# A change to a kernel

A Trainium2 kernel in raw Bass. Each change is traced through the code before it is run; then its result is given, and at the end why.

## The inputs

From the reference program:

~~~python
D_MODEL = 1024
BATCH = 1
SEQ = 1024
DEPTH = 2
DEC_BATCH = 8
DEC_SEQ = 4
PAST_LEN = 4096
PAGE_SIZE = 128
N_MIXERS = 2
N_ATTN_LAYERS = (DEPTH + 1) // 2
N_MLSTM_LAYERS = DEPTH // 2
N_META = 16
EPS = 1e-6
ATT_HEADS = 16
ATT_KV_HEADS = 4
ATT_GROUP = ATT_HEADS // ATT_KV_HEADS
ATT_HEAD_DIM = D_MODEL // ATT_HEADS
WINDOW = 128
ATT_BLOCK = 128
NUM_BUCKETS = 32
MAX_DISTANCE = 128
ML_HEADS = 4
ML_DK = (D_MODEL // 2) // ML_HEADS
ML_DV = D_MODEL // ML_HEADS
ML_CHUNK = 64
GATE_SOFTCAP = 15.0
D_FF = 4 * D_MODEL
kernel_name = "hybrid_swa_sink_mlstm_decoder_step"
~~~

The reference program's inputs, by name, type and shape:

~~~text
x_prompt: float32 [1, 1024, 1024]
x_sample: float32 [8, 4, 1024]
cache_k: float32 [1, 8, 128, 4, 64]
cache_v: float32 [1, 8, 128, 4, 64]
state_C: float32 [1, 8, 4, 128, 256]
state_n: float32 [1, 8, 4, 128]
state_m: float32 [1, 8, 4]
meta_tokens: float32 [16, 1024]
rel_table: float32 [32, 16]
norm_mix: float32 [2, 1024]
norm_mlp: float32 [2, 1024]
attn_w_qkv: float32 [1, 1024, 1536]
attn_q_norm: float32 [1, 64]
attn_k_norm: float32 [1, 64]
attn_sinks: float32 [1, 16]
attn_w_o: float32 [1, 1024, 1024]
mlstm_w_in: float32 [1, 1024, 3072]
mlstm_w_gate: float32 [1, 1024, 8]
mlstm_b_gate: float32 [1, 8]
mlstm_out_norm: float32 [1, 1024]
mlstm_w_out: float32 [1, 1024, 1024]
mlp_w_up: float32 [2, 1024, 4096]
mlp_w_down: float32 [2, 4096, 1024]
~~~

## The kernel

This version passes the check below. Parts that the changes do not touch are left out, as marked.

~~~python
from contextlib import ExitStack
import numpy as np
import concourse.bass as bass
from concourse import mybir
F32 = mybir.dt.float32
F32R = mybir.dt.float32r
ACT = mybir.ActivationFunctionType
ALU = mybir.AluOpType
AX = mybir.AxisListType.X
P = 128
D = 1024
KC = D // P
# ... lines 13 to 15 left out
NBLK = SEQ // BLK
# ... lines 17 to 25 left out
QH, KH, HD, WIN = 16, 4, 64, 128
# ... lines 27 to 32 left out
BUCKETS, MAX_DISTANCE = 32, 128
LINE = 384
# ... lines 35 to 97 left out
def bucket_constant():
    out = np.zeros((BUCKETS + 1, LINE), np.float32)
    exact = BUCKETS // 2
    for e in range(LINE):
# ... lines 102 to 122 left out
def build(nc, a, out, scratch):
    with ExitStack() as ctx:
# ... lines 125 to 171 left out
        bias = at("bias", R0 + 8608 + 9216, [P, QH, 2 * BLK])
# ... lines 173 to 179 left out
        sinks = at("sinks", at_c + 160, [P, QH])
        nsinks = at("nsinks", at_c + 224, [P, QH])
# ... lines 182 to 188 left out
        ps = ctx.enter_context(nc.psum_tensor("ps", [P, 8, 512], F32))
# ... lines 190 to 200 left out
        gains_t, gains_ready = sem("gains_t"), sem("gains_ready")
# ... lines 202 to 208 left out
        norm_ln, norm_rstd = sem("norm_ln"), sem("norm_rstd")
# ... lines 210 to 241 left out
        def split_hi_static(act, u):
            if u == 1:
                act.wait_ge(k0_in, 16)
            if u < U_END:
                split_hi(act, u % 4, (u // 2) % 2, u % 2, is_down(u), raw_target(u // 2) if u != 1 else None,
                         outs_through(u - 4) if u >= 4 else None)
        def split_lo_static(dve, u):
            if u < U_END:
                split_lo(dve, u % 4, (u // 2) % 2, u % 2, is_down(u), u + 1)
# ... lines 251 to 255 left out
        def chunk_mms(slot, k, kc, cols, bank, hi, lo, k_of, start, stop, w=TG):
# ... lines 257 to 291 left out
                last = chunk_mms(u % 4, k, 8, slice(0, P), out_banks(n), hi, lo, k, k == 0, k == KC - 1, w)
            last.then_inc(out_ready, 1)
        SQ_ACT = 6
        def sq_base(m):
            return SQ_ACT + KC * (m - 1)
        def acc_base(m):
            return TILES + (KC - 1) * (m - 1)
        def part_base(m):
            return KC * (m + 2)
        def norm_cols(m):
            return slice(0, COL_M if m == 3 else TP)
        def norm_hi_act(act, m, f, x, h_hi):
            t = norm_cols(m)
            nc.scalar.activation(h_hi[:, f, t], x[:, f, t], ACT.Copy,
                                 scale=gains[:, gain_of[m], f:f + 1]).then_inc(norm_hi, 1)
        def norm_act(act, m, f, x, h_hi):
            norm_hi_act(act, m, f, x, h_hi)
            norm_sq_act(act, m, f, x)
        def norm_sq_act(act, m, f, x):
            t = norm_cols(m)
            if f >= 2:
                act.wait_ge(norm_acc, acc_base(m) + max(1, f - 2))
            nc.scalar.activation(sq[f % 2][:, t], x[:, f, t], ACT.Square).then_inc(norm_sq, 1)
        def norm_lo_dve(dve, m, f, x, h_hi, h_lo):
            dve.wait_ge(norm_hi, part_base(m) + f + 1)
            t = norm_cols(m)
            nc.vector.scalar_tensor_tensor(out=h_lo[:, f, t], in0=x[:, f, t], scalar=gains[:, gain_of[m], f:f + 1],
                                           in1=h_hi[:, f, t].bitcast(F32), op0=ALU.mult, op1=ALU.subtract
                                           ).then_inc(norm_lo, 1)
        def norm_acc_dve(dve, m, f):
            dve.wait_ge(norm_sq, sq_base(m) + f + 1)
            if f >= 2:
                dve.wait_ge(norm_acc, acc_base(m) + f - 1)
            first = sq[0] if f == 1 else acc
            t = norm_cols(m)
            nc.vector.tensor_tensor(acc[:, t], first[:, t], sq[f % 2][:, t], ALU.add).then_inc(norm_acc, 1)
        def norm_bank(m, g):
            if g < 2 or m == 0:
                return 6 + g % 2
            return out_banks(N_IN) + 1 if m == 2 else out_banks((N_MLP0, N_MLP1)[m // 2] - 1)
        def norm_pe(pe, m, g):
            pe.wait_ge(norm_acc, acc_base(m + 1) if m else (3, 6, TILES)[g])
            if g == 2 and m == 0:
                pe.wait_ge(norm_ln, 1)
            elif g == 2 and m != 2:
                pe.wait_ge(out_free, (N_MLP0, N_MLP1)[m // 2])
            w = TG1 if m == 3 else TG
            nc.tensor.matmul(ps[:, norm_bank(m, g), 0:w], ones, (acc if m else diag)[:, g * w:g * w + w],
                             start=True, stop=True).then_inc(norm_summed, 1)
        def first_rstd_act(act, g):
            act.wait_ge(norm_summed, g + 1)
            nc.scalar.activation(rstd[:, g, :], ps[:, 6 + g % 2, 0:TG], ACT.Ln, scale=1.0 / D, bias=eps[:, 0:1]
                                 ).then_inc(norm_ln, 1)
            act.wait_ge(norm_ln, g + 1)
            nc.scalar.activation(rstd[:, g, :], rstd[:, g, :], ACT.Exp, scale=-0.5).then_inc(norm_rstd, 1)
        def norm_rstd_act(act, m):
            r, w = (rstd1(), TG1) if m == 3 else (rstd[:, :, :], TG)
            for g in range(3):
                act.wait_ge(norm_summed, 3 * m + g + 1)
                nc.scalar.activation(r[:, g, :], ps[:, norm_bank(m, g), 0:w], ACT.Ln, scale=1.0 / D,
                                     bias=eps[:, 0:1]).then_inc(norm_ln, 1)
            act.wait_ge(norm_ln, 3 * m + 3)
            nc.scalar.activation(r, r, ACT.Exp, scale=-0.5).then_inc(norm_rstd, 1)
        def times_rstd(dst, n, scale=1.0, rows=slice(0, P), w=TG):
            r = rstd[rows, :, :] if w == TG else rstd1(rows)
            nc.vector.scalar_tensor_tensor(out=dst, in0=ps[rows, out_banks(n):out_banks(n) + 3, 0:w], scalar=scale,
                                           in1=r, op0=ALU.mult, op1=ALU.mult
                                           ).then_inc(out_free, 1)
        def x_rows(c):
            return BLK if c < NBLK else LAST
        small = [(head_ones, a["const"][:, CONST_COLS:CONST_ALL])]
        for half in range(2):
            small += [(qk_gain[HD * half:HD * half + HD, 0:1], a["attn_q_norm"].rearrange("a d -> d a")),
                      (qk_gain[HD * half:HD * half + HD, 1:2], a["attn_k_norm"].rearrange("a d -> d a"))]
        for s in range(4):
            gp, ip = divmod(s, 2)
            small += [(sinks[:, 4 * s:4 * s + 4].rearrange("p (a b) -> p a b", a=2),
                       bass.AP(a["attn_sinks"].tensor, 8 * gp + 2 * ip, [[0, P], [4, 2], [1, 2]]))]
        def tok(c):
            return x_tok[:, c, :] if c < NBLK else x_tok_8[0:LAST, :]
# ... lines 372 to 379 stand in the diff
            t = slice(c0 * P, min(c1 * P, TP))
            sp.wait_ge(x_by_act, c1)
            sp.wait_ge(x_by_dve, c1)
            sp.dma_start(scratch["x0"][:, :, t], x[:, :, t]).then_inc(x_saved, 16)
        def x_tile_wait(eng, c):
            eng.wait_ge(x_in[c], 16 if c < NBLK else 32)
        turn_banks = ((6, 7), (1, 2), (4, 5), (6, 7), (1, 2), (4, 5), (6, 7), (2, 5), (6, 7))
        turn_free = {3: ((x_by_act, 1), (x_by_dve, 1)), 4: ((x_by_act, 2), (x_by_dve, 2)),
                     5: ((x_by_act, 3), (x_by_dve, 3)), 6: ((x_by_act, 4), (x_by_dve, 4)),
                     7: ((x_by_dve, 5), (x_by_dve, 6)), 8: ((x_by_act, 7), (x_by_dve, 7))}
        def turn_x_pe(pe, c):
            x_tile_wait(pe, c)
            n = x_rows(c)
            for half in range(2):
                if c in turn_free:
                    taken, count = turn_free[c][half]
                    pe.wait_ge(taken, count)
                for f in range(4):
                    last = nc.tensor.transpose(ps[:, turn_banks[c][half], f * P:f * P + n],
                                               tok(c)[:, (4 * half + f) * P:(4 * half + f + 1) * P], ident[0:n, 0:n])
                last.then_inc(xt_ready, 1)
        def take_x(eng, c, half):
            n = x_rows(c)
            eng.wait_ge(xt_ready, 2 * c + half + 1)
            src = ps[:, turn_banks[c][half], :].rearrange("p (f n) -> p f n", f=4)[:, :, 0:n]
            return x[:, 4 * half:4 * half + 4, c * P:c * P + n], src
        def take_x_act(act, c):
            o, i = take_x(act, c, 0)
            nc.scalar.activation(o, i, ACT.Copy).then_inc(x_by_act, 1)
        def take_x_dve(dve, c):
            o, i = take_x(dve, c, 1)
            nc.vector.tensor_copy(o, i).then_inc(x_by_dve, 1)
        def squares_x_act(act, c):
            x_tile_wait(act, c)
            if c:
                act.wait_ge(norm_sq, c)
            n = x_rows(c)
            nc.scalar.activation(squares[0:n, :], tok(c), ACT.Square, accum_out=ssq[0:n, c:c + 1]).then_inc(norm_sq, 1)
        def squares_x_dve(dve, c):
            n = x_rows(c)
            nc.vector.tensor_tensor_reduce(out=tok(c), in0=tok(c), in1=tok(c), scale=1.0, scalar=0.0, op0=ALU.mult,
                                           op1=ALU.add, accum_out=ssq[0:n, c:c + 1]).then_inc(x_by_dve, 1)
        def diag_pool(pool):
            for c in range(TILES):
                n = x_rows(c)
                if c < SQ_ACT:
                    pool.wait_ge(norm_sq, c + 1)
                else:
                    pool.wait_ge(x_by_dve, TILES + c - SQ_ACT + 1)
                if c == NBLK:
                    pool.wait_ge(norm_acc, NBLK)
                elif c == 0:
                    pool.wait_ge(ident_in, 16)
                    pool.wait_ge(rel_one, 2)
                nc.gpsimd.tensor_tensor(diag[0:n, c * P:c * P + n], ident[0:n, 0:n],
                                        ssq[0:n, c:c + 1].to_broadcast([n, n]), ALU.mult).then_inc(norm_acc, 1)
        GROUP_TILES = (3, 6, TILES)
        def first_hi_act(act, g):
            c = slice(g * TG, g * TG + TG)
            for f in range(KC):
                if f % 4 == 0:
                    act.wait_ge((x_by_act, x_by_dve)[f // 4], GROUP_TILES[g])
                nc.scalar.activation(h_hi[:, f, c], x[:, f, c], ACT.Copy, scale=gains[:, gain_of[0], f:f + 1]
                                     ).then_inc(norm_hi, 1)
        def first_lo_dve(dve, g):
            c = slice(g * TG, g * TG + TG)
            for f in range(KC):
                dve.wait_ge(norm_hi, KC * g + f + 1)
                nc.vector.scalar_tensor_tensor(out=h_lo[:, f, c], in0=x[:, f, c], scalar=gains[:, gain_of[0], f:f + 1],
                                               in1=h_hi[:, f, c].bitcast(F32), op0=ALU.mult, op1=ALU.subtract
                                               ).then_inc(norm_lo, 1)
        def first_group_pe(pe, u, g, sides=None, between=None):
            pe.wait_ge(w_lo_ready, u + 1)
            c = slice(g * TG, group_end(g, TG))
            o = ps[:, out_banks(u) + g, 0:c.stop - c.start]
            for k in range(KC):
                if u == 0:
                    pe.wait_ge(norm_hi, KC * g + k + 1)
                if sides:
                    sides(k)
                for i, w in enumerate((w_hi, w_lo)):
                    nc.tensor.matmul(o, w_block(w, u % 4, k, 8, slice(0, P)), h_hi[:, k, c],
                                     start=k == 0 and i == 0, stop=False)
            if between is not None:
                turn_x_pe(pe, between)
            for k in range(KC):
                if u == 0:
                    pe.wait_ge(norm_lo, KC * g + k + 1)
                last = nc.tensor.matmul(o, w_block(w_hi, u % 4, k, 8, slice(0, P)), h_lo[:, k, c],
                                        start=False, stop=k == KC - 1)
            if g == 2:
                last.then_inc(out_ready, 1)
            elif u == 0:
                last.then_inc(first_done, 1)
        def gains_pe(pe):
            pe.wait_ge(gains_in, 48)
            nc.tensor.transpose(ps[:, 3, 0:5 * KC], gain_rows[:, :], ident[0:5 * KC, 0:5 * KC]
                                ).then_inc(gains_t, 1)
# ... lines 478 to 494 stand in the diff
            first_group_pe(pe, 0, 1, between=8)
            first_group_pe(pe, 1, 1)
            pe.wait_ge(x_by_act, TILES)
            norm_pe(pe, 0, 0)
            first_group_pe(pe, 0, 2)
            pe.wait_ge(x_by_dve, TILES)
            first_group_pe(pe, 1, 2)
            norm_pe(pe, 0, 1)
# ... lines 503 to 509 stand in the diff
            first_group_pe(pe, 2, 2, lambda k: first_sides_pe(pe, KC + k))
        def first_sides_pe(pe, k):
            if k == 3:
                qkv_side_pe(pe, 0, 0)
            elif k == 6:
                pe.wait_ge(line_c, 1)
                qkv_side_pe(pe, 0, 1)
            elif k == KC + 1:
                qkv_side_pe(pe, 0, 2)
            elif k in (KC + 3, KC + 5, KC + 7):
                qkv_side_pe(pe, 1, (k - KC - 3) // 2)
        def first_units_act(act):
# ... lines 522 to 529 stand in the diff
            for c in (3, 4, 5):
                take_x_act(act, c)
            first_hi_act(act, 1)
            take_x_act(act, 6)
            take_x_act(act, 7)
            squares_x_act(act, 1)
            squares_x_act(act, 2)
            take_x_act(act, 8)
            first_hi_act(act, 2)
            split_hi_static(act, 2)
            first_rstd_act(act, 0)
            for c in (3, 4, 5):
                squares_x_act(act, c)
            first_rstd_act(act, 1)
            first_rstd_act(act, 2)
        def first_drain_dve(dve, g):
            dve.wait_ge(norm_rstd, g + 1)
            if g < 2:
                dve.wait_ge(first_done, g + 1)
            else:
                dve.wait_ge(out_ready, 1)
            nc.vector.scalar_tensor_tensor(out=vT[:, g * TG:g * TG + TG], in0=ps[:, g, 0:TG], scalar=1.0,
                                           in1=rstd[:, g, :], op0=ALU.mult, op1=ALU.mult
                                           ).then_inc(first_free if g < 2 else out_free, 1)
        def first_units_dve(dve):
            take_x_dve(dve, 0)
            take_x_dve(dve, 1)
# ... lines 557 to 564 stand in the diff
            for c in (3, 4, 5):
                take_x_dve(dve, c)
            first_lo_dve(dve, 1)
            for c in (6, 7, 8):
                take_x_dve(dve, c)
            first_lo_dve(dve, 2)
            split_lo_static(dve, 2)
            first_drain_dve(dve, 0)
            for c in (6, 7, 8):
                squares_x_dve(dve, c)
            dve.wait_ge(const_in, 16 * len(small))
            nc.vector.tensor_scalar(nsinks[:, :], sinks[:, :], -1.0, None, ALU.mult)
            nc.vector.tensor_scalar(s_sink[:, 1:2], s_sink[:, 0:1], -1.0, None, ALU.mult)
            nc.vector.tensor_scalar(qk_gain[:, 0:1], qk_gain[:, 0:1], HD ** -0.5, None, ALU.mult)
            nc.vector.tensor_scalar(bg15[:, :], bgate[:, :], 1.0 / CAP, None, ALU.mult)
            first_drain_dve(dve, 1)
            first_drain_dve(dve, 2)
            dve.wait_ge(out_ready, 2)
# ... lines 583 to 590 stand in the diff
        KV_COLS = {0: QH * HD + KH * HD, 1: QH * HD, 2: QH * HD + P, V_LAST: QH * HD + KH * HD + P}
        def load_qkv_unit(sp, r, j):
            w = a["attn_w_qkv"][0].rearrange("(k p) n -> p k n", p=P)
            done = raw_in[r % 2]
            u = 2 * r + j
            if u in KV_COLS:
                sp.dma_start(raw_k8[:, r % 2, :, P * j:P * j + P], w[:, :, KV_COLS[u]:KV_COLS[u] + P]
                             ).then_inc(k0_in if u == 1 else done, 16)
                return
            gp, i = divmod(u - 3, 4)
            for g in range(2):
                c0 = gp * 512 + g * 256 + i * HD
                sp.dma_start(raw_k8[:, r % 2, :, P * j + HD * g:P * j + HD * g + HD], w[:, :, c0:c0 + HD]
                             ).then_inc(done, 16)
        def load_qkv(sp, r):
            for j in range(2):
                load_qkv_unit(sp, r, j)
        def load_wo(sp, r):
            w = a["attn_w_o"][0].rearrange("(gp g i d) n -> gp g d i n", gp=2, g=2, i=4)
            c0 = 256 * (r - U_WO // 2)
            for gp in range(2):
                for g in range(2):
                    sp.dma_start(raw_k8[HD * g:HD * g + HD, r % 2, 4 * gp:4 * gp + 4, :],
                                 w[gp, g][:, :, c0:c0 + 256]).then_inc(raw_in[r % 2], 16)
        def load_cols(sp, w, r, c0):
            sp.dma_start(raw_k8[:, r % 2, :, :],
                         w.rearrange("(k p) n -> p k n", p=P)[:, :, c0:c0 + 256]).then_inc(raw_in[r % 2], 16)
        V_UNITS, K_UNITS = 1, 2
        def qk_dst(u):
            c = u - V_UNITS
            return kn[:, c, :] if c < K_UNITS else q[:, c - K_UNITS, :]
        def side_bank(s):
            return 4 if s >= 3 * (V_LAST - 1) else 6 + s % 2
        def qkv_side_pe(pe, u, g):
            s = 3 * u + g
            if s >= 2:
                t = s - 1 if u == V_LAST - 1 else s - 2
                pe.wait_ge(v_taken, t + 1) if t < 3 * V_UNITS else pe.wait_ge(qk_ln, t + 1 - 3 * V_UNITS)
            elif s == 0:
                pe.wait_ge(norm_ln, 3)
            if u >= V_UNITS:
                pe.wait_ge(head_lo, u - V_UNITS + 1)
                o = ps[:, side_bank(s), 0:TG]
                nc.tensor.matmul(o, head_ones_r[:, :], hsq_hi[:, g * TG:g * TG + TG], start=True, stop=False)
                nc.tensor.matmul(o, head_ones_r[:, :], hsq_lo[:, g * TG:g * TG + TG], start=False, stop=True
                                 ).then_inc(qk_sum, 1)
            else:
                pe.wait_ge(out_free, u + 1)
                src = vT
                for t in range(4 * g, min(4 * g + 4, TILES)):
                    n = x_rows(t)
                    last = nc.tensor.transpose(ps[0:n, side_bank(s), (t % 4) * P:(t % 4) * P + P],
                                               src[:, t * P:t * P + n], ident)
                last.then_inc(vt_ready, 1)
        def qkv_pe(pe):
            for u in range(3, 12):
                if u < V_LAST:
                    pe_unit(pe, u, u, h_hi, h_lo, lambda g, u=u: qkv_side_pe(pe, u - 1, g), side_at=(4, 5, 6))
                else:
                    pe.wait_ge(qk_ln, 3 * (u - 1 - V_UNITS))
                    pe_unit(pe, u, u, h_hi, h_lo, lambda i: att_first_pe(pe, i), side_at=(2, 3, 4, 6))
        def qkv_side_act(act, u, groups=range(3)):
            for g in groups:
                s = 3 * (u - V_UNITS) + g
                act.wait_ge(qk_sum, s + 1)
                if u > V_UNITS:
                    act.wait_ge(qk_normed, s - 2)
                else:
                    act.wait_ge(vt_ready, 3 * V_UNITS)
                nc.scalar.activation(head_rstd[:, g, :], ps[:, side_bank(3 * u + g), 0:TG], ACT.Ln,
                                     scale=1.0 / HD, bias=eps[:, 0:1]).then_inc(qk_ln, 1)
                act.wait_ge(qk_ln, s + 1)
                nc.scalar.activation(head_rstd[:, g, :], head_rstd[:, g, :], ACT.Exp, scale=-0.5
                                     ).then_inc(qk_rstd, 1)
        def qkv_act(act):
            for u in range(1, 12):
                split_hi_static(act, u + AHEAD)
                if V_UNITS < u < V_LAST:
                    qkv_side_act(act, u - 1)
                elif u == V_LAST:
# ... lines 671 to 703 left out
        def qkv_dve(dve):
            for u in range(2, 12):
                if u < V_LAST:
                    split_lo_static(dve, u + AHEAD)
# ... lines 708 to 765 left out
        rel_ext = at("rel_ext", R3 + NBLK * D * 4, [BUCKETS + 1, QH])
        bucket = at("bucket", R3 + NBLK * D * 4 + 64, [BUCKETS + 1, LINE])
        line = at("line", R0 + 35232, [QH, LINE])
        s_bias = at("s_bias", R1, [P, WIN + NS])
        line_in, line_mm, line_c = sem("line_in"), sem("line_mm"), sem("line_c")
        bias_in = sem("bias_in")
        rel_one = sem("rel_one")
        k0_in, first_done, first_free = sem("k0_in"), sem("first_done"), sem("first_free")
        def bias_pool(pool):
            pool.dma_start(bucket[:, :], a["buckets"]).then_inc(line_in, 16)
            pool.dma_start(rel_ext[0:BUCKETS, :], a["rel_table"]).then_inc(line_in, 16)
        def head_of(step, k):
            return 8 * (step // 2) + 4 * (k // 2) + 2 * (step % 2) + k % 2
        def line_src(base, dims):
            return bass.AP(scratch["line"].tensor, base, dims)
        def line_write(sp):
            sp.wait_ge(line_c, 1)
            sp.dma_start(scratch["line"][:, 0:COPIES, :], line[:, :].unsqueeze(1).to_broadcast([QH, COPIES, LINE])
                         ).then_inc(line_out, 16)
        def bias_read(sp):
# ... lines 786 to 788 left out
            for p0 in range(0, P, COPIES):
                sp.dma_start(bias[p0:p0 + COPIES, :, :],
                             line_src(BLK - 1 - p0, [[LINE - 1, COPIES], [BLK * LINE, QH], [1, 2 * BLK]])
# ... lines 792 to 1000 left out
        def att_first_dve(dve):
# ... lines 1002 to 1007 left out
            split_lo_static(dve, V_LAST + AHEAD)
# ... lines 1009 to 1043 left out
        small += [(s_sink[64 * half:64 * half + 64, 0:1],
                   bass.AP(a["attn_sinks"].tensor, 0, [[1, QH], [0, NS], [1, 1]])) for half in range(2)]
# ... lines 1046 to 1050 left out
        def sample_loads(sp):
# ... lines 1052 to 1055 left out
            for half in range(2):
                sp.dma_start(s_bias[64 * half:64 * half + 64, :],
                               line_src(BLK - 1, [[BLK * LINE, QH], [LINE - 1, NS], [1, WIN + NS]])
# ... lines 1059 to 1225 left out
        def project_act(act, u0, n0, m, x, h_hi):
            for c in range(KC):
                split_hi_static(act, u0 + c + AHEAD)
                act.wait_ge(out_free, n0 + c + 1)
                norm_act(act, m, c, x, h_hi)
        def project_dve(dve, u0, n0, m, x, h_hi, h_lo):
            for c in range(KC):
                split_lo_static(dve, u0 + c + AHEAD)
# ... lines 1234 to 1684 left out
        def mlp_slice_pe(pe, layer, u0, n0, i, hi, lo, entry):
            if entry:
                pe.wait_ge(w_lo_ready, u0 + 2)
                pe.wait_ge(out_free, n0)
                pe.wait_ge(norm_ln, 6 * layer + 6)
# ... lines 1690 to 2059 left out
        def in_act(act):
            for c in range(24):
                split_hi_static(act, U_IN + c + AHEAD)
# ... lines 2063 to 2076 left out
        def in_dve(dve):
            for c in range(24):
                n = N_IN + 1 + c
                split_lo_static(dve, U_IN + c + AHEAD)
# ... lines 2081 to 2129 left out
        def hview(bank, n, rows=P):
# ... lines 2131 to 2555 left out
        def out_dve(dve):
            for c in range(KC):
                split_lo_static(dve, U_OUT + c + AHEAD)
# ... lines 2559 to 2574 left out
        def out_act(act):
            for c in range(KC + 1):
                if c < KC:
                    split_hi_static(act, U_OUT + c + AHEAD)
# ... lines 2579 to 2783 left out
        def _(pool):
            nc.gpsimd.memset(rel_ext[BUCKETS:BUCKETS + 1, :], 1.0).then_inc(rel_one, 1)
# ... lines 2786 to 2871 left out
_SCRATCH = {"x0": [P, KC, TP], "x1": [P, KC, TP], "og": [P, KC, TP], "line": [QH, BLK, LINE]}
# ... lines 2873 to 2892 left out
~~~

## The check

Each version is built for the chip and then run in the instruction-level simulator with its race detector on. The run must end, and the outputs must be finite and agree with the reference within bounds. A version can fail by a data race, a semaphore race, a deadlock, NaN or inf, wrong values, a read of memory that it has not written, or a refusal by the build. The simulator fills memory that was never written with NaN and refuses most reads of bytes that still belong to an earlier tile. The race detector takes semaphore waits and drains, with what follows from them, as order. Queue order serves between TensorE's matmuls and transposes, except in the row-tile case below; on another engine it does not order a compute instruction's write after an earlier compute instruction's read, whatever the distance. It also counts as data races, when nothing orders them, two engines on one PSUM bank and 32-partition quadrant, reads included; two matmuls from different row tiles of one tiling mode into one bank and quadrant; and two Pool instructions in which different Q7 cores both read or both write the same 16 partitions, the cores being counted from each operand's start partition. A wait on an engine's compute instruction covers its earlier compute instructions. Most reads of SBUF or PSUM bytes last written under another tensor's name are refused, padding included.

## Change 1, to the kernel above

~~~diff
--- before.py
+++ after.py
@@ -372,8 +372,10 @@
         def load_x(sp):
             for c in range(NBLK):
                 sp.dma_start(tok(c), a["x_prompt"][0, c * P:c * P + P, :]).then_inc(x_in[c], 16)
-                if c in (2, 3):
-                    load_qkv_unit(sp, 0, c - 2)
+                if c == 1:
+                    load_qkv_unit(sp, 0, 0)
+                if c == 4:
+                    load_qkv_unit(sp, 0, 1)
             sp.dma_start(x_tok_8[0:SAMPLE, :], a["x_sample"].rearrange("b s d -> (b s) d")).then_inc(x_in[NBLK], 16)
             sp.dma_start(x_tok_8[SAMPLE:LAST, :], a["meta_tokens"]).then_inc(x_in[NBLK], 16)
         def x_save(sp, c0, c1):
@@ -478,17 +480,18 @@
         def line_pe(pe):
             pe.wait_ge(line_in, 32)
             pe.wait_ge(rel_one, 2)
-            pe.wait_ge(norm_ln, 2)
-            nc.tensor.matmul(ps[0:QH, 7, 0:LINE], rel_ext[:, :], bucket[:, :], start=True, stop=True
+            nc.tensor.matmul(ps[0:QH, 3, 64:64 + LINE], rel_ext[:, :], bucket[:, :], start=True, stop=True
                              ).then_inc(line_mm, 1)
         def first_units_pe(pe):
             pe.wait_ge(ident_in, 16)
             turn_x_pe(pe, 0)
             turn_x_pe(pe, 1)
             gains_pe(pe)
+            line_pe(pe)
             turn_x_pe(pe, 2)
             turn_x_pe(pe, 3)
             first_group_pe(pe, 0, 0, lambda k: turn_x_pe(pe, 4) if k == 4 else None, between=5)
+            pe.wait_ge(line_c, 1)
             first_group_pe(pe, 1, 0, between=6)
             turn_x_pe(pe, 7)
             pe.wait_ge(x_by_act, 6)
@@ -503,7 +506,6 @@
             norm_pe(pe, 0, 2)
             pe.wait_ge(first_free, 1)
             first_group_pe(pe, 2, 0)
-            line_pe(pe)
             pe.wait_ge(first_free, 2)
             first_group_pe(pe, 2, 1, lambda k: first_sides_pe(pe, k))
             pe.wait_ge(out_free, 1)
@@ -522,8 +524,8 @@
             take_x_act(act, 0)
             squares_x_act(act, 0)
             take_x_act(act, 1)
+            split_hi_static(act, 0)
             take_x_act(act, 2)
-            split_hi_static(act, 0)
             act.wait_ge(gains_ready, 1)
             first_hi_act(act, 0)
             split_hi_static(act, 1)
@@ -557,8 +559,10 @@
             dve.wait_ge(gains_t, 1)
             nc.vector.tensor_copy(gains[:, :, :].rearrange("p m k -> p (m k)"), ps[:, 3, 0:5 * KC]
                                   ).then_inc(gains_ready, 1)
+            dve.wait_ge(line_mm, 1)
+            nc.vector.tensor_copy(line[:, :], ps[0:QH, 3, 64:64 + LINE]).then_inc(line_c, 1)
+            split_lo_static(dve, 0)
             take_x_dve(dve, 2)
-            split_lo_static(dve, 0)
             dve.wait_ge(gains_ready, 1)
             first_lo_dve(dve, 0)
             split_lo_static(dve, 1)
@@ -583,8 +587,6 @@
             dve.wait_ge(x_saved, 32)
             dve.wait_ge(norm_hi, 3 * KC)
             times_rstd(grp(qk_dst(1)), 1)
-            dve.wait_ge(line_mm, 1)
-            nc.vector.tensor_copy(line[:, :], ps[0:QH, 7, 0:LINE]).then_inc(line_c, 1)
             hsq_lo_dve(dve, 1)
             qkv_side_dve(dve, 0)
             split_lo_static(dve, 3)
~~~

### Trace

1. Hunks in order.
 - `load_x`: qkv unit 0 is loaded after tile 1 and unit 1 after tile 4 (`raw_in[0]`, `k0_in`).
 - `line_pe`: loses `wait_ge(norm_ln, 2)`; output moves from bank 7, columns 0:384, to bank 3, columns 64:448.
 - `first_units_pe`: `line_pe` now follows `gains_pe`, and `pe.wait_ge(line_c, 1)` is added before `first_group_pe(pe, 1, 0, ...)`; the old call is removed.
 - ACT: `split_hi_static(act, 0)` moves before `take_x_act(act, 2)`.
 - DVE: the line copy goes right after the gains copy and reads bank 3; `split_lo_static(dve, 0)` moves before `take_x_dve(dve, 2)`; the old line copy is removed.

2. Loads. Unit 0 is in `KV_COLS`, so one DMA increments `raw_in[0]` by 16; unit 1 increments `k0_in` by 16, and `split_hi_static` waits `k0_in` for u == 1. Counts are unchanged. The printed loop has no wait before either DMA, so the loads cannot block.

3. Size of the line output. Columns 64 to 447 are 384 fp32, bytes 256 to 1791 of the 2 KiB bank. It fits. The gains transpose writes columns 0:40 of the same bank, so the bytes are disjoint. The matmul's `start=True` clears written-bits of quadrant 0 in bank 3 but leaves data alone, so the gains values survive it.

4. Who touches bank 3 around the matmul? PE runs `gains_pe`: `nc.tensor.transpose(ps[:, 3, 0:5 * KC], ...)` increments `gains_t` to 1. DVE runs `dve.wait_ge(gains_t, 1)` and then `tensor_copy(gains..., ps[:, 3, 0:5 * KC])`, which reads partitions 0 to 127 of bank 3, quadrant 0 included. Its completion is `gains_ready`.

5. Does anything hold the line matmul until that copy is finished? PE goes from `gains_pe` straight into `line_pe`, whose waits are `line_in` 32 and `rel_one` 2. `line_in` comes from the two Pool DMAs of `buckets` and `rel_table`; neither printed DMA waits for `gains_ready`. `rel_one` gets one increment from the `rel_ext` memset; the second increment is in left-out lines. The printed `diag_pool` also waits for 2 before its first product, and nothing printed ties that count to the gains copy. PE's earlier waits, `ident_in`, the `x_in` of tiles 0 and 1 and `gains_in`, all precede the transpose, so they cannot cover a copy that itself waits on the transpose.

6. Is disjointness by column enough? The line matmul writes `ps[0:QH, 3, ...]`, partitions 0 to 15, quadrant 0. DVE reads bank 3 quadrant 0 at the same time. The Trainium skill's PSUM page says a TensorE write against a VectorE read in one bank and quadrant collides even on disjoint columns. The check counts this as a data race. Before the change, the matmul was in bank 7, late, with a `norm_ln` wait. This suspicion stays open as the failure.

7. The reverse side: the second DVE copy waits `line_mm` 1, so it reads after the matmul. DVE issues the gains copy first, but that wait holds only DVE, not PE. `first_group_pe(pe, 1, 0)` appears to use bank 3 for unit 1 (`out_banks` is left out); the new `wait_ge(line_c, 1)` comes before it, and a wait on the line copy covers the earlier gains copy. That later access is guarded; the line matmul has no such guard.

8. Deadlock check. DVE's line copy needs `line_mm`, which PE reaches after turning tiles 0 and 1. Turns 0, 1 and 2 have no `turn_free` entry. Turn 3 waits for `x_by_act` 1 and `x_by_dve` 1, given by the takes of tile 0 before the gains copy. Turn 5 needs `x_by_dve` 3, from `take_x_dve(dve, 2)`, which now follows the line copy and `split_lo` of unit 0; those need `line_mm` and ACT's split of unit 0. ACT's split comes after its take of tile 1 and needs only the loaded weights as far as the printed lines show. No cycle appears.

9. Other waits: `line_write` and `qkv_side_pe` at k == 6 wait `line_c` 1, met earlier now. `line` sits at R0 + 35232; `bias` ends at R0 + 34208, so these two do not overlap. Other tenants of those bytes at the early moment are in left-out lines and are not guessed at.

10. Weighing: the unguarded pair of the PE line matmul and the DVE gains copy in bank 3, quadrant 0, is unordered on every schedule and occurs early, ahead of any doubtful point. The forecast is a data race reported as a PSUM bank conflict.

Verdict before the run: it fails with a data race (chance of passing: 6 in 100).

### Result

The version failed with a data race.

~~~text
PsumBankConflict: PSUM bank conflict (core 0): DVE READ(ps) and the earlier PE WRITE(ps) both use PSUM bank 3, partitions 0-31, and nothing orders them: the earlier instruction is PE instruction #18 and engine DVE is only synchronized with PE instructions through #17.
Prior Instruction I-6287 :  PE Matmult wait:S[rel_one]>=2 out=[dt.float32@ps_set+1600:[[4096, 16], [1, 384]]] in=[dt.float32@bucket_98_set:[[384, 33], [1, 384]], dt.float32@rel_ext_97_set:[[16, 33], [1, 16]]] start_tensor_calc=True stop_tensor_calc=True tile_size=(64, 32) tile_position=(0, 0)  update:S[line_mm]++1
Current Instruction I-3425 : DVE TensorCopy wait:S[gains_t]>=1 out=[dt.float32@gains_86_set:[[40, 128], [1, 40]]] in=[dt.float32@ps_set+1536:[[4096, 128], [1, 40]]]  update:S[gains_ready]++1
~~~

## Trying a fix

Steps 5 and 6 found this: the message's PE #18 is the line matmul, writing from ps+1600, and the DVE copy waits only for `gains_t`, covering PE through #17. `line_pe` must wait for `gains_ready`, the copy's completion, before that matmul.

~~~diff
--- before.py
+++ after.py
@@ -481,4 +481,5 @@
             pe.wait_ge(line_in, 32)
             pe.wait_ge(rel_one, 2)
+            pe.wait_ge(gains_ready, 1)
             nc.tensor.matmul(ps[0:QH, 3, 64:64 + LINE], rel_ext[:, :], bucket[:, :], start=True, stop=True
                              ).then_inc(line_mm, 1)
~~~

The DVE copy that raises `gains_ready` needs `gains_t` and the takes of tiles 0 and 1, all supplied before PE reaches the new wait, so no cycle closes. The conflicting pair becomes ordered. What remains is that `line_c` now comes before `x_saved` 32, so `line_write` and `bias_read` start earlier; the bias bytes likely overlap x, and the waits in the left-out lines of `bias_read` decide that. Chance of passing: 72 in 100.

The patched version passed the check.

The run confirms that one wait on `gains_ready` in `line_pe` orders the pair and that no cycle or later fault shows in the simulator; the patched version was not run on a chip. It cures the fault and keeps every hunk of the change. It gives up the overlap of the gains copy with the line matmul and with turn 2 behind it. The forecast's remark on `bias_read` guessed at left-out lines.

## Why change 1 failed

The deciding rule is the one on the Trainium skill's PSUM page: order between engines is needed per bank and 32-partition quadrant, and disjoint columns do not help. Before the change the line matmul used bank 7, late, behind `norm_ln` 2, so it never met the gains copy.

A chip is exposed too: by that page, an overlap raises `PSUM_COLLISION` and colliding reads mostly return wrong data, here the gains.

The trace in hindsight. Step 5 decided it, with the rule of step 6. Step 5 leaned on the left-out second `rel_one` increment, and the message settles that it did not order the pair. Step 7 guessed `out_banks` for unit 1. In step 9 the wait on `line_c` at k == 6 is made by `first_sides_pe`, ahead of its call of `qkv_side_pe`, not by `qkv_side_pe` itself. Steps 8 and 9 rest partly on left-out lines. The patched version keeps the early line copy and the split order of both engines and passes, so the doubts about a cycle and about the early write to `line` close for the simulator.

To carry over. When an access is moved into a PSUM bank and 32-partition quadrant that another engine also uses, look for an order between the two accesses, by a wait or by what follows from waits: free columns in the same bank and quadrant give no protection.
